# A change to a kernel

A Trainium2 kernel in Tile. Each change is traced through the code before it is run; then its result is given, and at the end why.

## The inputs

From the reference program:

~~~python
D_MODEL = 2048
BATCH = 1
SEQ = 256
DEPTH = 1
ATT_HEADS = 16
ATT_KV_HEADS = 2
HEAD_DIM = 64
ATT_WIDTH = ATT_HEADS * HEAD_DIM
KV_WIDTH = ATT_KV_HEADS * HEAD_DIM
GROUP = ATT_HEADS // ATT_KV_HEADS
WINDOW = 128
BLOCK = 128
ROT_DIM = HEAD_DIM // 4
ROPE_THETA = 500000.0
HG_HEADS = 8
HG_EXPAND = 128
HG_HEAD_V = 128
HG_F_WIDTH = HG_HEADS * HG_EXPAND
HG_V_WIDTH = HG_HEADS * HG_HEAD_V
CHUNK = 64
N_LB = DEPTH + 1
FFN_HIDDEN = ((8 * D_MODEL // 3 + 255) // 256) * 256
N_MOD = 6
IN_COLS = ATT_WIDTH + 2 * KV_WIDTH + 2 * HG_F_WIDTH + 2 * HG_V_WIDTH + 2 * D_MODEL
EPS = 1e-6
PLE_DIM = 256
ATT_HEAD_DIM = 64
ATT_WIDTH_2 = D_MODEL // 2
ATT_HEADS_2 = ATT_WIDTH_2 // ATT_HEAD_DIM
BAND_CHUNKS = 9
MAX_REL_DIST = 256
GLA_HEADS = 4
GLA_WIDTH = D_MODEL // 2
GLA_DV = GLA_WIDTH // GLA_HEADS
GLA_KEY_WIDTH = GLA_WIDTH // 2
GLA_DK = GLA_KEY_WIDTH // GLA_HEADS
GLA_GATE_RANK = 16
GLA_GATE_TAU = 16.0
MIX_WIDTH = ATT_WIDTH_2 + GLA_WIDTH
D_FF = 5632
CONV_WIDTH = 3
def setup_inputs(seed=0):
    out = dict(first_inputs(seed))
    for name, value in second_inputs(seed + 1).items():
        if name != "x":
            out[name + "_2"] = value
    return out
def setup_inputs(seed=0):
    import zlib
    import numpy as np
    out = dict(_drawn_inputs(seed))
    spreads = {}
    factors = {'attn_sinks': 2.68,
     'hg_lower_bounds': 3.502,
     'gla_norm_w_2': 3.563,
     'b_ffn_conv_2': 4.668,
     'norm_ple_w_2': 27.221,
     'att_rel_bias_2': 3.854}
    for name, (base, spread) in spreads.items():
        noise = np.random.default_rng([zlib.crc32(name.encode()), seed]).standard_normal(out[name].shape)
        drawn = base * np.exp(spread * noise) if base else spread * noise
        out[name] = __import__('jax').numpy.asarray(drawn.astype(out[name].dtype))
    for name, factor in factors.items():
        out[name] = (out[name] * factor).astype(out[name].dtype)
    return out
~~~

## The kernel

This version passes the check below. Parts that the changes do not touch are left out, as marked.

~~~python
from contextlib import ExitStack
import numpy as np
import concourse.bass as bass
import concourse.tile as tile
from concourse import mybir
F32 = mybir.dt.float32
F32R = mybir.dt.float32r
I32 = mybir.dt.int32
U8 = mybir.dt.uint8
AF = mybir.ActivationFunctionType
ALU = mybir.AluOpType
AX = mybir.AxisListType
PSUM = bass.MemoryType.PSUM
D = 2048
T = 256
KD = D // 128
FF = 5632
EPS = 1e-6
PARTS = ((0, 10), (10, 10), (20, 12), (32, 12))
COLS = (4, 4, 4, 2, 1, 1)
COLS_DOWN = (4, 4, 4, 2, 2)
NEG = -1.0e30
def _r(a, n):
    return list(range(a, a + n))
# ... lines 25 to 31 stand in the diff
    out = []
    for pi, (t0, nt) in enumerate(PARTS):
        for i in range(nt // 2):
            c = 128 * (t0 + 2 * i)
            out.append((f"{name}u{t0 // 2 + i}", w_up, _r(c, 256) + _r(FF + c, 256), _r(0, KD), "A"))
        out += _split(f"{name}d{pi}_", w_down, _r(t0, nt), COLS_DOWN if pi == len(PARTS) - 1 else (4, 4, 4, 4))
    return out
def _groups():
    g = []
    al = _r(0, KD)
    def w1(name, c, n, form="A"):
        g.append((name, "w_in", _r(c, n), al, form))
# ... lines 44 to 78 stand in the diff
    return g
def _half_units():
    hus = []
    for gi, (name, w, cols, kts, form) in enumerate(_groups()):
        if form == "S":
            for kt in kts:
                for h in range(2):
                    hus.append((gi, [kt], (1024 * h, 1024 * h + 1024), kt == 0, kt == KD - 1))
            continue
        nk = 1024 // len(cols)
        for a in range(0, len(kts), nk):
            hus.append((gi, kts[a:a + nk], (0, len(cols)), a == 0, a + nk >= len(kts)))
    return hus
def _pack_weights(inputs):
    groups, hus = _groups(), _half_units()
    out = np.empty((len(hus) // 2, 128, 2048), np.float32)
    mats = {}
    for i, (gi, kts, rng, _, _) in enumerate(hus):
        name, w, cols, _, _ = groups[gi]
# ... lines 98 to 111 left out
        for j, kt in enumerate(kts):
# ... lines 113 to 115 left out
_VECS = [
    ("b_ada", 96), ("g_pre_mix", 16), ("g_post_mix", 16), ("g_pre_ffn", 16), ("g_post_ffn", 16),
    ("hg_lower_bounds", 16), ("hg_norm", 1), ("norm_mix_w_2", 16), ("b_gla_gate_2", 4),
    ("gla_norm_w_2", 2), ("norm_ffn_w_2", 16), ("w_ffn_conv_2", 264), ("b_ffn_conv_2", 88),
    ("norm_ple_w_2", 16), ("final_norm_w_2", 16),
]
_VOFF = {}
_o = 0
for _n, _c in _VECS:
    _VOFF[_n] = _o
# ... lines 126 to 131 stand in the diff
    f = np.arange(256)
    ident = np.eye(128, dtype=np.float32)
    ones = np.ones((128, 128), np.float32)
# ... lines 135 to 191 left out
        self.slots = {}
# ... lines 193 to 197 left out
class Model:
    def __init__(self, ctx, tc, ins, out, dbg=None):
        self.tc, self.nc, self.ins, self.out, self.dbg = tc, tc.nc, ins, out, dbg
        pool = lambda name, bufs, **k: ctx.enter_context(tc.tile_pool(name=name, bufs=bufs, **k))
        self.cst = pool("cst", 1)
        self.s4 = pool("s4", 24)
# ... lines 204 to 214 left out
        self.sg = {}
# ... lines 216 to 218 left out
    def t(self, tag="t", shape=(128, 256), dt=F32, **k):
        return self.tp.tile(list(shape), dt, tag=tag, name=self.nm(tag), **k)
    def m(self, tag, shape, dt=F32, bufs=1):
        return self.mp.tile(list(shape), dt, tag=tag, name=self.nm(tag), bufs=bufs)
    def slot(self, name, dt=F32):
        return self.s4.tile([128, 1024], dt, tag="s4", name=self.nm(name))
    def f32s(self, name):
        return Tiles(self, name, 256)
# ... lines 227 to 230 left out
    def act(self, out, in_, func=AF.Copy, **k):
        self.nc.scalar.activation(out=out, in_=in_, func=func, **k)
    def tt(self, out, a, b, op):
        self.nc.vector.tensor_tensor(out=out, in0=a, in1=b, op=op)
    def add(self, out, a, b):
        self.tt(out, a, b, ALU.add)
    def mul(self, out, a, b):
        self.tt(out, a, b, ALU.mult)
    def sub(self, out, a, b):
        self.tt(out, a, b, ALU.subtract)
    def ts(self, out, a, s1, op0, s2=None, op1=None):
        if op1 is None:
            self.nc.vector.tensor_scalar(out=out, in0=a, scalar1=s1, scalar2=None, op0=op0)
        else:
            self.nc.vector.tensor_scalar(out=out, in0=a, scalar1=s1, scalar2=s2, op0=op0, op1=op1)
    def stt(self, out, a, s, b, op0, op1):
        self.nc.vector.scalar_tensor_tensor(out=out, in0=a, scalar=s, in1=b, op0=op0, op1=op1)
    def mm(self, out, lhsT, rhs, start=True, stop=True):
        self.nc.tensor.matmul(out, lhsT, rhs, start=start, stop=stop, skip_group_check=True)
    def vcol(self, name, i):
        o = _VOFF[name] + i
        return self.vec[:, o:o + 1]
    def vcols(self, name, i, n):
        o = _VOFF[name] + i
        return self.vec[:, o:o + n]
# ... lines 256 to 259 left out
    def splits(self, dst, kts, srcs):
        for kt, s in zip(kts, srcs):
            self.act(dst[kt][:, 0:256], s)
# ... lines 263 to 272 stand in the diff
        sq = self.t()
        self.act(sq, ps, AF.Sqrt, scale=1.0 / dim, bias=self.eps)
        self.nc.vector.reciprocal(out, sq)
    def first_norm(self, c1):
        self.crow = [self.slot("crow") for _ in range(2)]
        sq = []
        for i in range(4):
            sq.append(self.slot("sq"))
            self.act(sq[i], self.xt.slots[i].rearrange("p k c -> p (k c)"), AF.Square)
            r = self.misc()
            j = 512 * (i % 2)
            self.mm(r, self.ones[0:1, :], c1[i // 2][0:1, j:j + 512])
# ... lines 285 to 296 left out
    def setup(self):
# ... lines 298 to 309 left out
        self.ident, self.ones = cf[:, 0:128], cf[:, 128:256]
# ... lines 311 to 318 left out
        self.mod = self.cst.tile([128, 96], F32, name="mod")
        self.rstd = self.cst.tile([128, 256], F32, name="rstd")
# ... lines 321 to 336 left out
    def x(self, kt):
        return self.xt[kt]
    def plan(self):
        self.groups, self.hus = _groups(), _half_units()
        self.gidx = {g[0]: i for i, g in enumerate(self.groups)}
        gstart = {}
        for i, h in enumerate(self.hus):
            if h[2]:
                gstart[self.groups[h[0]][0]] = i
        at = {}
        def spread(units, a, b):
            for n, u in enumerate(units):
                i = a + (b - a) * n // len(units)
                at.setdefault(i, []).append(u)
        for kt in range(KD):
            at[2 * kt] = [kt, 16 + kt]
# ... lines 353 to 358 stand in the diff
            if st and i % 2 == 0:
                self.seq += [("p", i), ("p", i + 1)]
            self.seq += [("a", u) for u in at.get(i, [])]
            if st and i % 2 == 0:
                self.seq.append(("t", i // 2))
            self.seq += [] if st else [("p", i)]
            self.seq.append(("h", i))
            if st and i % 2:
                self.seq.append(("u", i // 2))
        self.loads = []
        for kind, i in self.seq:
            if kind == "a":
                self.loads.append((kind, i))
            elif kind == "h" and i % 2 == 0:
                self.loads.append((kind, i // 2))
        self.lp = self.early = self.flying = self.sp = 0
        self.raw, self.conv = {}, {}
        self.cv_done = 0
        self.hd = {}
# ... lines 378 to 386 stand in the diff
                for n in range(2):
                    self.nc.sync.dma_start(r[n], self.ins["ada"][i, :, 1024 * n:1024 * n + 1024])
            else:
# ... lines 390 to 392 left out
                t = self.rawp.tile([128, 2048], F32, tag="raw", name=self.nm("raw"))
                self.nc.sync.dma_start(t, self.ins["ada" if kind == "a" else "w"][i])
                r = [t[:, 0:1024], t[:, 1024:2048]]
            self.raw[(kind, i)] = r
            self.lp += 1
    def do_ada(self, u):
        r = self.raw.pop(("a", u))
        acc = self.m("adac", (128, 1), bufs=4)
# ... lines 401 to 407 stand in the diff
    def conv_high(self, i):
        r = self.raw[("h", i // 2)][i % 2]
# ... lines 410 to 420 left out
    def convert_to(self, i):
        while self.cv_done <= min(i, len(self.hus) - 1) and self.sp < len(self.seq):
            kind, k = self.seq[self.sp]
# ... lines 424 to 437 left out
    def do_mm(self, i):
        gi, kts, rng, first, last = self.hus[i]
        name, _, cols, allk, form = self.groups[gi]
# ... lines 441 to 464 left out
        for f, c0, nb in sub:
            for b in range(nb):
                ps = bank[n]
                n += 1
                for j, kt in enumerate(kts):
                    st = first and j == 0
                    en = last and j == len(kts) - 1
                    xt = rt[kt]
# ... lines 473 to 490 left out
    def later(self, d, fn, *a):
        self.pending.append([d, lambda: fn(*a)])
    def bg_step(self):
# ... lines 494 to 500 left out
        while self.bgq:
            kind = self.bgq[0][0]
# ... lines 503 to 518 left out
    def run(self):
        self.plan()
        self.setup()
        for i, (gi, kts, rng, first, last) in enumerate(self.hus):
            self.convert_to(i)
            name, form = self.groups[gi][0], self.groups[gi][4]
# ... lines 525 to 529 left out
            if name == "p0" and kts[0] == 4:
# ... lines 531 to 533 left out
            if last:
                self.after(name, self.gps)
            self.bg_step()
# ... lines 537 to 543 stand in the diff
                self.ensure(lambda: self.att_done == 8)
            self.rhs = self.attn
        elif pre == "yh":
            if name == "yh0":
                self.ensure(lambda: self.hg_done == 8)
            self.rhs = self.ohl
        elif name == "o0":
# ... lines 551 to 554 left out
        elif name == "o3":
            self.split_p()
        elif name == "pp0":
            self.rhs = self.phl
        elif name == "fu0":
            self.pre_ffn()
# ... lines 561 to 567 stand in the diff
            pass
        elif name == "p0":
            self.ensure(lambda: self.att2_done >= 4)
            self.rhs = self.yhl
        elif name == "su0" or name == "pg0":
            self.h = self.hn
            self.rhs = self.h
# ... lines 575 to 580 stand in the diff
        if first:
            self.act(acc, src, AF.Square)
        else:
            sq = self.t()
            self.act(sq, src, AF.Square)
            self.add(acc, acc, sq)
    def col_sum(self, acc):
        r = self.misc()
        self.mm(r[:, 0:256], self.ones, acc)
        return r[:, 0:256]
    def start_tile(self, kt):
# ... lines 592 to 595 left out
        G = self.G[:, kt:kt + 1]
# ... lines 597 to 602 left out
        self.act(h, n, AF.Identity, scale=G, bias=self.mod[:, kt:kt + 1])
# ... lines 604 to 613 left out
        self.act(h, n, AF.Identity, scale=G, bias=shift)
# ... lines 615 to 628 left out
    def rope_tables(self, pos):
# ... lines 630 to 641 left out
        for _ in range(4):
# ... lines 643 to 677 left out
        self.ts(self.cos, self.cos, self.rm, ALU.mult, self.rm1, ALU.add)
    def rope(self, src, dst):
        r = self.misc()
        self.mm(r[:, 0:256], self.rot, src)
        a = self.t()
        self.mul(a, r[:, 0:256], self.sin)
        b = self.t()
        self.mul(b, src, self.cos)
        self.add(dst, a, b)
    def af_q(self, rest, ps):
        j = int(rest)
# ... lines 689 to 703 stand in the diff
            for tt in range(2):
                self.nc.tensor.transpose(r[:, 128 * tt:128 * tt + 128], v[:, 128 * tt:128 * tt + 128], self.ident)
            self.act(self.vn.rearrange("p a b -> p (a b)"), r[:, 0:256])
        def g():
            r = self.misc()
            self.mm(r[:, 0:256], self.swap, self.kr[0])
# ... lines 710 to 724 left out
    def softmax_exp(self, lm, w, nh, sink=None):
        if sink is not None:
            self.act(w[:, 1, :], w[:, 1, :], AF.Exp)
        for h in range(nh):
            for t in range(2):
                sl = lm[:, h, 0:256] if t == 0 else lm[:, h, 256:384]
# ... lines 731 to 752 left out
    def attention1(self, i):
# ... lines 754 to 757 left out
        for e in range(2):
# ... lines 759 to 761 left out
            q = self.qT[i][64 * e:64 * e + 64, :]
            self.mm(r[:, 0:256], q[:, 128:256], kk)
            self.mm(r[:, 256:384], q[:, 0:128], kk[:, 0:128], False)
            ttr(lm[:, e, 0:256], r[:, 0:256], self.band, 0.125, -3.0e38, ALU.add, ALU.max, mx[:, 2 * e:2 * e + 1])
            ttr(lm[:, e, 256:384], r[:, 256:384], self.band[:, 128:256], 0.125, -3.0e38, ALU.add, ALU.max,
# ... lines 767 to 769 left out
        self.softmax_exp(lm, w, 2, sink)
        yield
        self.softmax_den(w, sink)
# ... lines 773 to 779 stand in the diff
        def vfun(e, tt):
            g = (2 * i + e) // 8
            return self.vn[:, tt, 64 * g:64 * g + 64]
        self.pv(PT, vfun, self.attn[i])
        self.att_done += 1
        if self.dbg and i == 7:
            for n in range(4):
                self.dbg(f"attn{n}", self.attn.slots[n])
    def af_st(self, rest, ps):
        self.fT = self.f32s("fT")
        self.iv = [self.slot("iv").rearrange("p (a c) -> p a c", a=2) for _ in range(2)]
# ... lines 791 to 808 left out
    def hgrn(self, h):
        sig, q = self.fT[h], self.qh[h]
        ST = self.ST[h % 2]
        X = self.m("X", (128, 512), bufs=4)
        F = self.m("F1", (128, 256))
        self.act(F, sig, AF.Identity, scale=self.omlb[:, h:h + 1], bias=self.lb[:, h:h + 1])
# ... lines 815 to 819 left out
        def up(X, F, m):
# ... lines 821 to 826 left out
            G = self.m(f"F{2 * m}", (128, n))
# ... lines 828 to 902 left out
        sq = self.t()
# ... lines 904 to 912 left out
        self.mul(osb, osb, rs)
        if self.dbg and h == 7:
            for n in range(2):
                self.dbg(f"oh{n}", self.fT.slots[n])
# ... lines 917 to 919 left out
        self.hg_done += 1
    def af_ga(self, rest, ps):
# ... lines 922 to 928 stand in the diff
            self.mg = self.f32s("mg")
        for b in range(4):
            self.mul(self.mg[4 * j + b], ps[b], self.sg[b])
    def af_g(self, rest, ps):
        j = int(rest)
# ... lines 934 to 936 left out
        for b in range(4):
            self.act(self.gate[4 * j + b], ps[b], AF.Sigmoid)
            self.gates.append(4 * j + b)
    def hg_out(self, h):
        g = self.gate[h]
        self.stt(g, self.fT[h], self.vcol("hg_norm", 0), g, ALU.mult, ALU.mult)
        self.split(self.ohl, h, g)
    def af_yh(self, rest, ps):
        j = int(rest)
        if j == 0:
            self.mhl = self.hls("mhl")
        ws = []
# ... lines 949 to 955 stand in the diff
    def y_sum(self, kt, y):
        if kt == 0:
            self.acc = self.m("k1", (128, 256), bufs=5)
# ... lines 959 to 977 stand in the diff
            kt = self.kt0 + b
            if self.kt0 >= 14:
                self.y_sum(kt, self.ys[kt])
            else:
# ... lines 982 to 997 stand in the diff
    def split_p(self):
        self.phl = self.hls("phl")
        self.splits(self.phl, [0, 1], [self.pT[:, kt, :] for kt in range(2)])
    def warm(self, func):
        w = self.m("warm", (128, 1))
        self.act(w, self.one, func)
    def af_pp(self, rest, ps):
# ... lines 1005 to 1033 stand in the diff
        n = self.ys
        hh = {}
        pair = lambda p: range(2 * p, 2 * p + 2) if p < KD // 2 else ()
        def norm(p):
            for kt in pair(p):
                self.mul(n[kt], self.x(kt), self.rstd)
        def modulate(p):
            for kt in pair(p):
                hh[kt] = self.t()
                self.act(hh[kt], n[kt], AF.Identity, scale=self.G[:, kt:kt + 1], bias=self.mod[:, 48 + kt:49 + kt])
# ... lines 1044 to 1047 left out
        def stage(p):
# ... lines 1049 to 1061 left out
    def af_fu(self, rest, ps):
# ... lines 1063 to 1066 left out
        ss = [self.lin(ps[b], self.t("sum", bufs=4)) for b in range(4)]
        def f():
            for b in range(2):
                self.act(ss[b], ss[b], AF.Silu)
            for b in range(2):
                self.mul(ss[b], ss[b], ss[2 + b])
        def g():
            for b in range(2):
                self.hid_put(2 * i + b, ss[b])
        self.later(1, f)
        self.later(2, g)
    def af_fd(self, rest, ps):
        pi = int(rest.split("_")[0])
# ... lines 1080 to 1085 stand in the diff
        for b in range(self.nb):
            y = self.ys[self.kt0 + b]
            ss[b] = self.lin(ps[b], y if pi == 0 else self.t("sum", bufs=4))
        for b in range(self.nb):
            kt = self.kt0 + b
            y = self.ys[kt]
            if end and self.kt0 == 14:
                self.add(y, y, ss[b])
                self.y_sum(kt, y)
            elif pi:
                self.later(1, self.add, y, y, ss[b])
                if end:
                    self.later(2, self.y_sum, kt, y)
    def post_ffn(self):
        self.y_rstd()
        self.new_h()
        def high(p):
            for kt in range(2 * p, 2 * p + 2) if p < KD // 2 else ():
# ... lines 1104 to 1127 stand in the diff
        d, g = self.hn[kt], self.vcol(gname, kt)
        self.act(d[:, 0:256], self.x(kt), AF.Copy, scale=g)
        self.h_low(gname, kt)
    def h_low(self, gname, kt):
        d, g = self.hn[kt], self.vcol(gname, kt)
        self.stt(d[:, 256:512], self.x(kt), g, d[:, 0:256].bitcast(F32), ALU.mult, ALU.subtract)
    def x_square(self, kt):
        if kt == 0:
            self.acc = self.m("k1", (128, 256), bufs=5)
        self.square_to(self.acc, self.x(kt), kt == 0)
    def x_rstd(self):
        self.rstd_from(self.col_sum(self.acc), D, self.rstd)
    def rstd_natural(self):
        r = self.misc()
        for tt in range(2):
            self.nc.tensor.transpose(r[:, 128 * tt:128 * tt + 128], self.rstd[:, 128 * tt:128 * tt + 128], self.ident)
        self.nc.vector.tensor_copy(self.rnat, r[:, 0:256].rearrange("p (a b) -> p a b", a=2)[:, :, 0])
    def rmul(self, out, s, scale=None):
        if scale is None:
# ... lines 1147 to 1168 stand in the diff
        self.later(4, self.rmul, self.glr, self.glr)
    def af_vg(self, rest, ps):
        j = int(rest)
        if j == 0:
            self.vg = []
            self.og = self.f32s("og")
        self.vg.append(self.slot("vg").rearrange("p (a c) -> p a c", a=2))
        self.bgq += [["gla", self.gla(h)] for h in range(2 * j, 2 * j + 2)]
        for tt in range(2):
            self.act(self.vg[j][:, tt, :], ps[tt], AF.Copy, scale=self.rnat[:, tt:tt + 1])
    def gla(self, h):
# ... lines 1180 to 1189 left out
        self.act(b, b, AF.Exp, scale=-1.0)
# ... lines 1191 to 1203 left out
        self.act(ls, ls, AF.Exp, scale=1.0 / 16.0)
# ... lines 1205 to 1210 left out
        X = E[:, 256:512]
# ... lines 1212 to 1248 left out
        sq = self.m("X", (128, 512), bufs=4)
# ... lines 1250 to 1256 left out
        self.act(rs, r[:, 0:256], AF.Sqrt, scale=1.0 / 256, bias=self.eps)
# ... lines 1258 to 1260 left out
        for e in range(2):
            self.mul(self.og[2 * h + e], self.og[2 * h + e], rs)
        if self.dbg and h == 3:
            for n in range(2):
                self.dbg(f"og{n}", self.og.slots[n])
        self.gla_done += 1
# ... lines 1267 to 1277 stand in the diff
            self.yhl = self.hls("yhl")
            self.att2_done = 0
            self.bias = {}
            self.bias_load(0)
            self.bias_load(1)
        va = self.slot("va").rearrange("p (a c) -> p a c", a=2)
        for tt in range(2):
            self.act(va[:, tt, :], ps[tt], AF.Copy, scale=self.rnat[:, tt:tt + 1])
        self.bgq += [["att2", self.attention2(j, i, self.qa[i], self.ka[i], va)] for i in range(4)]
# ... lines 1287 to 1296 left out
    def attention2(self, j, i, qt, kt, va):
# ... lines 1298 to 1326 left out
        def vfun(e, tt):
            c = 64 * (2 * i + e)
            return va[:, tt, c:c + 64]
        self.pv(PT, vfun, self.yhl[4 * j + i])
        self.att2_done += 1
        if self.dbg and self.att2_done == 8:
            for n in range(4):
                self.dbg(f"ya2_{n}", self.yhl.slots[n])
    def af_rg(self, rest, ps):
        j = int(rest)
        if j == 0:
            self.ensure(lambda: self.gla_done == 4)
# ... lines 1339 to 1346 stand in the diff
        for b in (0, 2):
            self.later(4 + b // 2, self.splits, self.yhl, [8 + 4 * j + b, 9 + 4 * j + b], ss[b:b + 2])
    def x_tile(self, kt, s, gname):
        self.add(self.x(kt), self.x(kt), s)
        self.later(1, self.h_tile, gname, kt)
        self.later(2 + kt % 4, self.x_square, kt)
    def af_p(self, rest, ps):
        if self.kt0 == 0:
            self.new_h()
        for b in range(self.nb):
            kt = self.kt0 + b
# ... lines 1358 to 1363 left out
    def af_su(self, rest, ps):
# ... lines 1365 to 1367 left out
        ss = [self.lin(ps[c], self.t("sum", bufs=4)) for c in range(4)]
# ... lines 1369 to 1372 left out
        def w1():
            for c in range(4):
                u = self.m("X", (128, 512), bufs=4)[:, 0:258]
                us.append(u)
                self.nc.gpsimd.memset(u[:, 0:2], 0.0)
                self.rmul(u[:, 2:258], ss[c])
        def w2():
            for c in range(4):
                a = self.t("sg", bufs=4)
                aa.append(a)
                self.act(a, us[c][:, 2:258], AF.Identity, scale=self.vcol("w_ffn_conv_2", 176 + bi[c]),
                         bias=self.vcol("b_ffn_conv_2", bi[c]))
        def w3():
# ... lines 1386 to 1402 left out
    def af_sd(self, rest, ps):
        end = int(rest.split("_")[0]) == len(PARTS) - 1
        if end and self.kt0 == 0:
            self.new_h()
            self.pps = self.f32s("pp")
            for a in range(4):
                self.pps[4 * a]
                self.nc.sync.dma_start(self.pps.slots[a], self.scr[a].rearrange("p (k t) -> p k t", k=4))
        for b in range(self.nb):
            kt = self.kt0 + b
            s = self.lin(ps[b], self.t("sum", bufs=4))
            if end:
                self.later(1, self.x_tile, kt, s, "norm_ple_w_2")
            else:
                self.later(1, self.add, self.x(kt), self.x(kt), s)
        if end and kt == KD - 1:
            self.later(7, self.x_rstd)
            if self.dbg:
# ... lines 1421 to 1450 stand in the diff
        Model(ctx, tc, ins, out, dbg).run()
def kernel(**inputs):
# ... lines 1453 to 1456 left out
    for name, a in _pack(inputs).items():
        arrays[f"in_{name}_dram"] = a
        args[name] = nc.dram_tensor(f"in_{name}_dram", a.shape, mybir.dt.from_np(a.dtype), kind="ExternalInput").ap()
    out = nc.dram_tensor("out_0_dram", (128, KD, T), F32, kind="ExternalOutput").ap()
# ... lines 1461 to 1465 left out
~~~

## The check

Each version is built for the chip and then run in the instruction-level simulator with its race detector on. The run must end, and the outputs must be finite and agree with the reference within bounds. A version can fail by a data race, a semaphore race, a deadlock, NaN or inf, wrong values, a read of memory that it has not written, or a refusal by the build. The simulator fills memory that was never written with NaN and refuses most reads of bytes that still belong to an earlier tile. Tile gives a tile its slot at its first write; tiles of one tag take their slots in the order in which the code first writes them, while other ready work may be reordered; a deadlock over slots is found when the kernel is built.

## Change 1, to the kernel above

~~~diff
--- before.py
+++ after.py
@@ -25,7 +25,7 @@
 def _split(name, w, kts, blocks):
     out, c = [], 0
     for j, n in enumerate(blocks):
-        out.append((f"{name}{j}", w, _r(128 * c, 128 * n), kts, "A"))
+        out.append((f"{name}{j}", w, _r(128 * c, 128 * n), kts, "A" if n == 4 else "C"))
         c += n
     return out
 def _ffn(name, w_up, w_down):
@@ -44,35 +44,36 @@
     w1("st", 2304, 1024, "S")
     g[-1][2].extend(_r(3328, 1024))
     w1("qh0", 1280, 512, "C")
-    w1("q0", 0, 512)
-    w1("q1", 512, 512)
-    w1("kv", 1024, 256)
+    w1("q0", 0, 512, "C")
+    w1("q1", 512, 512, "C")
+    w1("kv", 1024, 256, "C")
     w1("qh1", 1792, 512, "C")
     w1("g0", 4352, 512, "C")
     for j in range(4):
         w1(f"ga{j}", 5376 + 512 * j, 512, "C")
         g.append((f"ya{j}", "w_attn_proj", _r(512 * j, 512), _r(0, 8), "C"))
     w1("g1", 4864, 512, "C")
-    for j in range(4):
-        w1(f"gh{j}", 7424 + 512 * j, 512, "C")
-        g.append((f"yh{j}", "w_hgrn_proj", _r(512 * j, 512), _r(0, 8), "C"))
+    for j in range(5):
+        if j < 4:
+            w1(f"gh{j}", 7424 + 512 * j, 512, "C")
+        if j > 0:
+            g.append((f"yh{j - 1}", "w_hgrn_proj", _r(512 * (j - 1), 512), _r(0, 8), "C"))
     g += _split("o", "w_out", al, COLS)
     for j in range(4):
         g.append((f"pp{j}", "w_ple_proj_2", _r(512 * j, 512), _r(0, 2), "C"))
     g += _ffn("f", "w_ffn_in", "w_ffn_out")
     def w2(name, c, n, form="A"):
         g.append((name, "w_in_2", _r(c, n), al, form))
-    w2("kg", 3584, 512)
-    w2("qg", 3072, 512)
+    w2("qk", 3072, 1024, "C")
     w2("lr", 6144, 128)
     w2("vg0", 4096, 512, "B")
     w2("vg1", 4608, 512, "B")
     for j in range(2):
-        w2(f"ka{j}", 1024 + 512 * j, 512)
-        w2(f"qa{j}", 512 * j, 512)
+        w2(f"ka{j}", 1024 + 512 * j, 512, "C")
+        w2(f"qa{j}", 512 * j, 512, "C")
         w2(f"va{j}", 2048 + 512 * j, 512, "B")
-    w2("rg0", 5120, 512)
-    w2("rg1", 5632, 512)
+    w2("rg0", 5120, 512, "C")
+    w2("rg1", 5632, 512, "C")
     g += _split("p", "w_out_2", _r(0, 4) + _r(8, 8) + _r(4, 4), COLS)
     g += _ffn("s", "w_ffn_up_2", "w_ffn_down_2")
     g += _split("pg", "w_ple_gate_2", al, COLS)
@@ -126,6 +127,9 @@
     _o += _c
 NV = _o
 EARLY = 4
+LATE = 20
+CHUNKS = ((0, 4), (4, 4), (8, 4), (12, 2), (14, 2))
+OUTS = ((0, 2), (2, 2), (4, 4), (8, 4), (12, 4))
 LEVELS = (1, 2, 4, 8, 16, 32)
 def _consts():
     p = np.arange(128)
@@ -263,10 +267,13 @@
         for kt, s in zip(kts, srcs):
             self.sub(dst[kt][:, 256:512], s, dst[kt][:, 0:256].bitcast(F32))
     def lin(self, ps, out=None):
+        if out is None:
+            out = self.t()
+        if self.form == "C":
+            self.act(out, ps)
+            return out
         lo = self.t("lo", bufs=2)
         self.act(lo, ps[:, 256:512])
-        if out is None:
-            out = self.t()
         self.add(out, ps[:, 0:256], lo)
         return out
     def rstd_from(self, ps, dim, out):
@@ -353,6 +360,7 @@
         nb = gstart["pp0"] - 8
         spread(_r(32, 48), gstart["q0"], nb)
         spread(_r(80, 16), gstart["fu1"], gstart["fu11"])
+        self.late = [u for i in range(gstart["yh0"] + LATE, nb) for u in at.get(i, []) if u >= 32]
         self.seq = []
         for i in range(len(self.hus)):
             st = i < 2 * KD
@@ -378,9 +386,9 @@
     def load_ahead(self):
         while self.lp < len(self.loads):
             kind, i = self.loads[self.lp]
-            early = kind == "a" and i < 32
+            early = kind == "a" and (i < 32 or i in self.late)
             if early:
-                if self.early >= EARLY:
+                if self.early >= (EARLY if i < 32 else 2):
                     return
                 self.early += 1
                 r = [self.slot("ada") for _ in range(2)]
@@ -401,7 +409,7 @@
         ttr = self.nc.vector.tensor_tensor_reduce
         ttr(r[0], r[0], self.crow[0], 1.0, self.vcol("b_ada", u), ALU.mult, ALU.add, acc)
         ttr(r[1], r[1], self.crow[1], 1.0, acc, ALU.mult, ALU.add, self.mod[:, u:u + 1])
-        if u < 32:
+        if u < 32 or u in self.late:
             self.early -= 1
         else:
             self.flying -= 1
@@ -537,7 +545,7 @@
         self.finish()
     def before(self, name):
         pre = name.rstrip("0123456789_")
-        if pre in ("q", "kv", "qh", "ga", "g", "gh", "fu", "su", "kg", "qg", "lr", "vg", "ka", "qa", "va", "rg", "pg"):
+        if pre in ("q", "kv", "qh", "ga", "g", "gh", "fu", "su", "qk", "lr", "vg", "ka", "qa", "va", "rg", "pg"):
             self.rhs = self.h
         if pre == "ya":
             if name == "ya0":
@@ -561,7 +569,7 @@
             self.rhs = self.h
         elif pre in ("fd", "sd"):
             self.rhs = self.hid
-        elif name == "kg":
+        elif name == "qk":
             self.post_ffn()
             self.rhs = self.h
         elif name == "rg0":
@@ -575,6 +583,7 @@
     def after(self, name, ps):
         pre = name.rstrip("0123456789_")
         self.kt0 = self.groups[self.gidx[name]][2][0] // 128
+        self.form = self.groups[self.gidx[name]][4]
         self.nb = len(self.groups[self.gidx[name]][2]) // 128
         getattr(self, "af_" + pre)(name[len(pre):], ps)
     def square_to(self, acc, src, first):
@@ -689,15 +698,16 @@
         if j == 0:
             self.qT = self.f32s("qT")
         for b in range(4):
-            self.lin(ps[b], self.qT[4 * j + b])
+            self.act(self.qT[4 * j + b], ps[b])
         for b in range(4):
             q = self.qT[4 * j + b]
             self.later(1 + b, self.rope, q, q)
     def af_kv(self, rest, ps):
         self.kr = [self.m("k1", (128, 256), bufs=5) for _ in range(2)]
         self.vn = self.m("k1", (128, 256), bufs=5).rearrange("p (a b) -> p a b", a=2)
-        k = self.lin(ps[0], self.t("sum", bufs=4))
-        v = self.lin(ps[1], self.t("sum", bufs=4))
+        k, v = self.t("sum", bufs=4), self.t("sum", bufs=4)
+        self.act(k, ps[0])
+        self.act(v, ps[1])
         def f():
             self.rope(k, self.kr[0])
             r = self.misc()
@@ -773,7 +783,7 @@
         for e in range(2):
             for t, sl in ((0, lm[:, e, 0:256]), (1, lm[:, e, 256:384])):
                 c = 2 * e + t
-                self.act(sl, sl, AF.Copy, scale=w[:, 3, c:c + 1])
+                self.ts(sl, sl, w[:, 3, c:c + 1], ALU.mult)
         yield
         PT = self.p_transpose(lm)
         yield
@@ -922,7 +932,12 @@
         for b in range(4):
             self.sg[b] = self.t("sg", bufs=4)
             self.act(self.sg[b], ps[b], AF.Sigmoid)
-    af_gh = af_ga
+    def af_gh(self, rest, ps):
+        j = int(rest)
+        if j == 0:
+            self.gh = self.f32s("gh")
+        for b in range(4):
+            self.act(self.gh[4 * j + b], ps[b], AF.Sigmoid)
     def af_ya(self, rest, ps):
         j = int(rest)
         if j == 0:
@@ -949,7 +964,7 @@
         for b in range(4):
             w = self.t("sum", bufs=4)
             ws.append(w)
-            self.mul(w, ps[b], self.sg[b])
+            self.mul(w, ps[b], self.gh[4 * j + b])
             self.later(1, self.add, w, w, self.mg[4 * j + b])
         for b in (0, 2):
             self.later(2 + b // 2, self.splits, self.mhl, [4 * j + b, 4 * j + b + 1], ws[b:b + 2])
@@ -959,19 +974,24 @@
             self.ysq = []
         if kt < 12:
             self.square_to(self.acc, y, kt == 0)
-            return
-        sq = self.t("sg", bufs=4)
-        self.act(sq, y, AF.Square)
-        self.ysq.append(sq)
+        else:
+            sq = self.t("sg", bufs=4)
+            self.act(sq, y, AF.Square)
+            self.ysq.append(sq)
+        self.act(y, y, AF.Copy, scale=self.gg[:, kt:kt + 1])
+    def gains(self, gate0, gname):
+        self.gg = self.m("gg", (128, 16))
+        self.mul(self.gg, self.mod[:, gate0:gate0 + 16], self.vcols(gname, 0, 16))
     def y_rstd(self):
         r = self.misc()[:, 0:256]
         self.mm(r, self.ones, self.acc, True, False)
         for n, sq in enumerate(self.ysq):
-            self.mm(r, self.ones, sq, False, n == 3)
+            self.mm(r, self.ones, sq, False, n == len(self.ysq) - 1)
         self.rstd_from(r, D, self.rstd)
     def af_o(self, rest, ps):
         if self.kt0 == 0:
             self.ys = self.f32s("y")
+            self.gains(32, "g_post_mix")
         for b in range(self.nb):
             self.lin(ps[b], self.ys[self.kt0 + b])
         for b in range(self.nb):
@@ -982,16 +1002,12 @@
                 self.later(2 + b // 2, self.y_sum, kt, self.ys[kt])
         if self.kt0 == 8:
             self.later(4, self.warm, AF.Sqrt)
-    def residual(self, gate0, gname, kts):
-        if kts[0] == 0:
-            self.gg = self.m("gg", (128, 16))
-            self.mul(self.gg, self.mod[:, gate0:gate0 + 16], self.vcols(gname, 0, 16))
-        ws = {}
-        for n, kt in enumerate(kts):
-            for k in kts[:2] if n == 0 else kts[n + 1:n + 2]:
-                ws[k] = self.t()
-                self.mul(ws[k], self.ys[k], self.rstd)
-            self.stt(self.x(kt), ws.pop(kt), self.gg[:, kt:kt + 1], self.x(kt), ALU.mult, ALU.add)
+    def residual(self, kts):
+        a, n = kts[0], len(kts)
+        y = self.ys.slots[a // 4][:, a % 4:a % 4 + n, :]
+        x = self.xt.slots[a // 4][:, a % 4:a % 4 + n, :]
+        self.tt(y, y, self.rstd.unsqueeze(1).to_broadcast([128, n, 256]), ALU.mult)
+        self.add(x, x, y)
     def load_p(self):
         self.pT = self.m("lm", (128, 2, 256), bufs=2)
         self.nc.sync.dma_start(self.pT, self.ins["p"])
@@ -1005,29 +1021,38 @@
         j = int(rest)
         if j == 0:
             self.y_rstd()
+        if j < 3:
+            self.pp_out(j, ps)
+        else:
+            self.pp_last = ps
+        if j == 0:
+            for a, n in CHUNKS:
+                self.residual(_r(a, n))
+            self.G = self.m("G", (128, 16))
+            self.stt(self.G, self.mod[:, 64:80], 1.0, self.vcols("g_pre_ffn", 0, 16), ALU.add, ALU.mult)
+            self.xsq = {}
+        else:
+            self.x1_squares(j - 1)
+            if self.dbg and j == 3:
+                for i in range(4):
+                    self.dbg(f"x1_{i}", self.xt.slots[i])
+    def pp_out(self, j, ps):
         st = self.slot("pps").rearrange("p (k t) -> p k t", k=4)
         for b in range(4):
             self.act(st[:, b, :], ps[b])
         self.nc.sync.dma_start(self.scr[j].rearrange("p (k t) -> p k t", k=4), st)
-        if j == 0:
-            self.residual(32, "g_post_mix", _r(0, KD))
-            self.G = self.m("G", (128, 16))
-            self.stt(self.G, self.mod[:, 64:80], 1.0, self.vcols("g_pre_ffn", 0, 16), ALU.add, ALU.mult)
-            self.xsq = {}
-        else:
-            self.x1_squares(_r(4 * j - 4, 4))
-            if self.dbg and j == 3:
-                for i in range(4):
-                    self.dbg(f"x1_{i}", self.xt.slots[i])
-    def x1_squares(self, kts):
-        for kt in kts:
-            self.xsq[kt] = self.t("sg", bufs=4)
-            self.act(self.xsq[kt], self.x(kt), AF.Square)
+    def x1_squares(self, i):
+        a, n = CHUNKS[i]
+        sq = self.slot("sq").rearrange("p (k c) -> p k c", c=256)
+        self.act(sq[:, 0:n, :], self.xt.slots[a // 4][:, a % 4:a % 4 + n, :], AF.Square)
+        for k in range(n):
+            self.xsq[a + k] = sq[:, k, :]
     def pre_ffn(self):
         r = self.misc()
+        self.x1_squares(3)
+        self.x1_squares(4)
+        self.pp_out(3, self.pp_last)
         for kt in range(KD):
-            if kt not in self.xsq:
-                self.x1_squares([kt])
             self.mm(r[:, 0:256], self.ones, self.xsq[kt], kt == 0, kt == KD - 1)
         self.rstd_from(r[:, 0:256], D, self.rstd)
         self.h = self.hls("h")
@@ -1080,6 +1105,8 @@
         if pi == 0 and self.kt0 == 0:
             self.ys = self.f32s("y")
         end = pi == len(PARTS) - 1
+        if end and self.kt0 == 0:
+            self.gains(80, "g_post_ffn")
         if end and self.kt0 == 8:
             self.later(3, self.warm, AF.Sqrt)
         ss = {}
@@ -1104,24 +1131,24 @@
                 self.act(self.hn[kt][:, 0:256], self.x(kt), AF.Copy, scale=self.vcol("norm_mix_w_2", kt))
         def stage(p):
             if p + 1 < KD // 2:
-                self.residual(80, "g_post_ffn", [2 * p + 2, 2 * p + 3])
+                self.residual([2 * p + 2, 2 * p + 3])
             high(p + 1)
             for kt in range(2 * p, 2 * p + 2):
                 self.h_low("norm_mix_w_2", kt)
-        self.residual(80, "g_post_ffn", [0, 1])
+        self.residual([0, 1])
         high(0)
         for p in range(KD // 2):
             if p < 3:
                 stage(p)
             else:
-                self.later(p - 2, stage, p)
+                self.later(2 * p - 4, stage, p)
         for kt in range(KD):
-            self.later(8 + kt // 2, self.x_square, kt)
-        self.later(17, self.x_rstd)
-        self.later(18, self.rstd_natural)
+            self.later(11 + kt // 2, self.x_square, kt)
+        self.later(20, self.x_rstd)
+        self.later(21, self.rstd_natural)
         self.h = self.hn
         if self.dbg:
-            self.later(18, lambda: [self.dbg(f"x2_{i}", self.xt.slots[i]) for i in range(4)])
+            self.later(21, lambda: [self.dbg(f"x2_{i}", self.xt.slots[i]) for i in range(4)])
     def new_h(self):
         self.hn = self.hls("h")
     def h_tile(self, gname, kt):
@@ -1147,22 +1174,14 @@
             self.mul(out, s, self.rstd)
         else:
             self.stt(out, s, scale, self.rstd, ALU.mult, ALU.mult)
-    def linr(self, ps, out, scale=None, d=1):
-        s = self.lin(ps, self.t("sum", bufs=4))
-        self.later(d, self.rmul, out, s, scale)
-    def af_kg(self, rest, ps):
+    def af_qk(self, rest, ps):
         self.gup = self.slot("gup")[0:16, 0:512]
         self.nc.sync.dma_start(self.gup, self.ins["gup"])
         self.qg, self.kg = self.f32s("qg"), self.f32s("kg")
-        for b in range(4):
-            k = self.kg[b]
-            self.lin(ps[b], k)
-            self.later(12, self.rmul, k, k)
-    def af_qg(self, rest, ps):
-        for b in range(4):
-            q = self.qg[b]
-            self.lin(ps[b], q)
-            self.later(4, self.rmul, q, q, 128.0 ** -0.5)
+        for b in range(8):
+            t = (self.qg if b < 4 else self.kg)[b % 4]
+            self.act(t, ps[b])
+            self.later(6 + b % 4, self.rmul, t, t, 128.0 ** -0.5 if b < 4 else None)
     def af_lr(self, rest, ps):
         self.glr = self.m("k1", (128, 256), bufs=5)
         self.lin(ps[0], self.glr)
@@ -1267,11 +1286,11 @@
     def af_ka(self, rest, ps):
         self.ka = self.f32s("ka")
         for b in range(4):
-            self.linr(ps[b], self.ka[b][:, ::-1])
+            self.rmul(self.ka[b][:, ::-1], ps[b])
     def af_qa(self, rest, ps):
         self.qa = self.f32s("qa")
         for b in range(4):
-            self.linr(ps[b], self.qa[b], 0.125)
+            self.rmul(self.qa[b], ps[b], 0.125)
     def af_va(self, rest, ps):
         j = int(rest)
         if j == 0:
@@ -1339,8 +1358,8 @@
         ss = []
         for b in range(4):
             kt = 4 * j + b
-            s = self.lin(ps[b], self.t("sum", bufs=4))
-            self.later(1, self.rmul, s, s)
+            s = self.t("sum", bufs=4)
+            self.rmul(s, ps[b])
             self.later(2, self.act, s, s, AF.Silu)
             self.later(3 + b // 2, self.stt, s, self.og[kt], self.vcol("gla_norm_w_2", kt % 2), s, ALU.mult, ALU.mult)
             ss.append(s)
@@ -1421,30 +1440,46 @@
                 self.later(7, lambda: [self.dbg(f"x4_{i}", self.xt.slots[i]) for i in range(4)])
     def af_pg(self, rest, ps):
         kts = _r(self.kt0, self.nb)
-        ss = [self.lin(ps[b], self.t("sum", bufs=4)) for b in range(self.nb)]
-        def w1():
+        ss = [self.t("sum", bufs=4) for _ in kts]
+        for s, p in zip(ss, ps):
+            if self.form == "C":
+                self.rmul(s, p)
+            else:
+                self.lin(p, s)
+        def w1(form=self.form):
             for s in ss:
-                self.rmul(s, s)
+                if form != "C":
+                    self.rmul(s, s)
+            for s in ss:
                 self.act(s, s, AF.Sigmoid)
+            if kts[-1] == KD - 1:
+                self.warm(AF.Sqrt)
         def w2():
             for kt, s in zip(kts, ss):
                 self.mul(s, s, self.pps[kt])
+            for kt, s in zip(kts, ss):
                 self.add(self.x(kt), self.x(kt), s)
         def w3():
             if kts[0] == 0:
                 self.acc = self.m("k1", (128, 256), bufs=5)
+                self.ysq = []
             for kt in kts:
-                self.square_to(self.acc, self.x(kt), kt == 0)
-        for d, f in enumerate((w1, w2, w3)):
-            self.later(d + 1, f)
+                x = self.x(kt)
+                if kt < 14:
+                    self.square_to(self.acc, x, kt == 0)
+                else:
+                    self.ysq.append(self.t("sg", bufs=4))
+                    self.act(self.ysq[-1], x, AF.Square)
+                self.act(x, x, AF.Copy, scale=self.vcol("final_norm_w_2", kt))
+        for d, f in zip((1, 2, 2) if kts[0] >= 14 else (1, 2, 3), (w1, w2, w3)):
+            self.later(d, f)
     def finish(self):
         self.bg_drain()
-        self.x_rstd()
-        for i in range(4):
-            for kt in range(4 * i, 4 * i + 4):
-                x = self.x(kt)
-                self.stt(x, x, self.vcol("final_norm_w_2", kt), self.rstd, ALU.mult, ALU.mult)
-            self.nc.sync.dma_start(self.out[:, 4 * i:4 * i + 4, :], self.xt.slots[i])
+        self.y_rstd()
+        for a, n in OUTS:
+            x = self.xt.slots[a // 4][:, a % 4:a % 4 + n, :]
+            self.tt(x, x, self.rstd.unsqueeze(1).to_broadcast([128, n, 256]), ALU.mult)
+            self.nc.sync.dma_start(self.out[:, a:a + n, :], x)
 def build(tc, ins, out, dbg=None):
     with ExitStack() as ctx:
         ctx.enter_context(tc.manual_schedule())
~~~

### Trace

1. The diff, in order.
 - `_split`: form "C" for four-block groups (`o`, `p`, `pg`, and the `fd`/`sd` blocks of 4).
 - `_groups`: `q`, `kv`, `ka`, `qa`, `rg` become "C"; `gh`/`yh` are skewed by one; `kg`+`qg` merge into `qk` with 1024 columns.
 - `LATE`, `CHUNKS`, `OUTS`; `lin` has a "C" branch.
 - `plan`, `load_ahead`, `do_ada`: late ada units use tag `s4`, two units at most.
 - `before`/`after`: `qk`, `self.form`.
 - `af_q`, `af_kv`, softmax scaling: ACT and DVE swaps.
 - `af_gh`: own `gh` tiles (4 slots); `af_yh` reads them.
 - `y_sum`, `gains`, `y_rstd`, `residual`: the gain is folded into y, with a broadcast multiply.
 - `af_pp`, `pp_out`, `x1_squares`, `pre_ffn`: squares move from tag `sg` to `s4`; the last pp PSUM is read later.
 - `post_ffn`: delays; `af_qk`, `af_ka`, `af_qa`, `af_rg`, `af_pg`, `finish`.

2. Form "C" and `lin`. Old `af_q` used `self.lin`, adding `ps[:, 0:256]` and `ps[:, 256:512]`. The unchanged consumers of "C" groups, such as `self.act(st[:, b, :], ps[b])` in pp, read 256 columns once. Does any caller meet a stale form? `self.form` is set in `after` before the `af_` call, and the printed `lin` calls run directly in `af_` bodies. `af_pg` captures it with `def w1(form=self.form)`, so its delayed function is safe. `fu`, `su` and `lr` remain "A".

3. `qk`: len(cols)=1024 gives `nk = 1`, so 16 half units, one kt each. Eight 256-column fp32 outputs total 8 KiB per partition, four banks' worth, the same as four full-bank "A" blocks. The bank selection and the start flags in `do_mm` are left out; nothing printed shows that eight blocks fail.

4. Does every `hn` tile exist before `qk` reads it? Let qk begin at half unit i0. `post_ffn` runs in `before`. Stages 0, 1, 2 run at once, completing kt 0 to 5. Stage 3 has delay 2 for kt 6 and 7, needed at i0+6. Stage 5 has delay 6 for kt 10, needed at i0+10. Stage 7 has delay 10 for kt 14, needed at i0+14. Each is traced in time, whether a delay of d runs d or d-1 steps on.

5. Is rstd written before its users? `self.later(20, self.x_rstd)` is queued at i0. Last x update: stage 6, delay 8; squares have delays 11 to 18. `af_qk` runs at i0+15 with delay 6 to 9, so its first step is i0+21 against i0+20 (or 20 against 19). `lr` has two half units, ends at i0+17, and delay 4 gives the same step 21. `vg0` ends at i0+25, after `rstd_natural` with delay 21. `ka0` ends later still, so its immediate `rmul` sees the new value.

6. In `pg0`, `rmul(s, p)` is immediate too. The last `sd` queues x_rstd with delay 7; `pg0` has eight half units of two kts, so its `after` comes eight steps later. The order holds.

7. Gain folding. `y_sum` squares y first, then runs `self.act(y, y, AF.Copy, scale=self.gg[...])`; a per-partition scale on ACT is legal (the Trainium skill's ScalarE page lists scale as an immediate or a [128,1] pointer). `residual` then gives x + y·gg·rstd, equal to the old `stt`. `gg` for the mixer reads mod 32..47, the first third of the spread from q0 to pp0-8, while o0 ends at pp0-25. For the FFN, mod 80..95 finish by fu11, before the last `fd` part. Second `gains` follows all reads of the first.

8. `y_rstd`: o and fd collect kt 12 to 15, four entries; in `pg`, `kt < 14` leaves two. `n == len(self.ysq) - 1` stops correctly both times. In `finish`, `bg_drain` precedes it. Squares come before the final gain scales x. `OUTS` covers 0-2, 2-4, 4-8, 8-12, 12-16 without crossing a slot.

9. pp squares. `x1_squares(j - 1)` covers chunks 0, 1, 2; `pre_ffn` covers 3 and 4 before the sum over 16 tiles. Not counting `xt`, five `sq` slots, y 4, new h 8, phl 1, crow 2 make 20, plus staging slots that drain by DMA. `pp_last` is read in `before("fu0")`, ahead of fu0's matmuls.

10. gh/yh order: gh0, gh1, yh0, gh2, yh1, gh3, yh2, yh3. `gh[4j..]` is written before yh j reads it. `before` sets rhs to h or ohl each time.

11. Slots (`s4`, 24) at yh. After gh1: crow 2, h 8, ohl 4, mg 4, gh 2 = 20. yh0 frees mg0 and gh0 and adds mhl 2: 20. gh2: 21; yh1: 21; gh3: 22. Whether `xt` lives in this pool is in left-out lines.

12. Late ada units, four slots, on top of 21 give 25. Can this lock? The first unit takes 22 and 23, the second takes 24 and waits for one. The first unit's `do_ada` needs only its own DMA, `crow` and earlier vector work, whose weights precede it in load order; it then frees two. Every waiting unit has a consumable one ahead. The gh3 write follows the last h matmul, so h slots are also coming free.

13. A tighter spot is gh0/gh1, now written before `ensure(lambda: self.hg_done == 8)`. If heads 0 to 3 were unfinished, crow 2, h 8, mg 4, fT 2, qh 2, iv 2, gate 2, ohl 2 already make 24, and a gh write could block ACT ahead of hgrn work. But ya0 already forces attention done, and 44 more ga/ya half units, then g1 and gh0, step the background before gh0 is written. Heads 0 to 3 have probably finished then, freeing halves of fT, qh, iv and gate. The step rate is left out, so this stays open.

14. Operands: `rmul` takes one PSUM input with SBUF rstd, within the VectorE rule of one PSUM tensor input. `self.ts(sl, sl, w[...])` is the same product as before. The broadcast of `rstd` has step 0 in a middle dimension of a read only, which names valid bytes.

15. Weighing: values, delays and gains follow through. The riskiest new accesses are the `gh` and late-ada slots in `s4`; for the ada units, the decrement `self.early -= 1` after an independently runnable `do_ada` closes the loop, while gh0 against unfinished hgrn heads remains possible but unlikely. The forecast is a pass, with a slot deadlock as the main alternative.

Verdict before the run: it passes the check (chance of passing: 68 in 100).

### Result

The version passed the check.

## Why change 1 passed

A near version deadlocked:

~~~text
DeadlockException: Deadlock detected!
Tile gh_1064_6576 (needed by I-6577, InstActivation from kernel.py::235) is waiting for a slot of tag 's4' of pool 's4' (bufs=24); all of that tag's slots are held by ada_1047_6421, ada_1048_6422, ada_1060_6520, ada_1061_6521, crow_25_147, crow_26_148, gh_1011_6169, h_112_435, h_139_570, h_166_705, h_193_840, h_220_975, h_243_1102, h_50_205, h_81_296, mg_732_4288, mg_806_4772, mg_881_5254, mhl_1039_6350, mhl_1042_6383, ohl_572_3277, ohl_671_3896, ohl_926_5566, ohl_943_5661.
[cut]
~~~

From that version to this one (the hunks that bear on the fault; 14 others are left out):

~~~diff
--- before.py
+++ after.py
@@ -129,5 +128,7 @@
 NV = _o
 EARLY = 4
-LATE = 0
+LATE = 20
+CHUNKS = ((0, 4), (4, 4), (8, 4), (12, 2), (14, 2))
+OUTS = ((0, 2), (2, 2), (4, 4), (8, 4), (12, 4))
 LEVELS = (1, 2, 4, 8, 16, 32)
 def _consts():
~~~

The tightest place is tag `s4`, 24 slots, while `gh` and late ada tiles overlap. `self.late` begins at `gstart["yh0"] + LATE`. After `yh0` the live slots are crow 2, h 8, ohl 4, mg 3, gh 1, mhl 2: 20, exactly the message's non-ada holders. The near version has `LATE = 0`, so two ada units (`ada_1047`, `ada_1048`, `ada_1060`, `ada_1061`) filled the other 4, and `gh_1064`, the `gh2` write on ACT, found none.

Likely the ada units could not be freed because their DVE readers stand behind vector work that needs ACT, and ACT was stopped at I-6577; the message names holders, not that chain.

In `plan`, `if h[2]` tests the range tuple, which is never empty, so `gstart["yh0"]` is the last half unit of `yh0`, and `LATE = 20` puts the first late unit's use at the eighth and last half unit of `gh3` (`gh2` 8, `yh1` 4, `gh3` 8). By then the `gh2` and `yh1` writes are past, and the `gh3` write follows the last matmul that reads the eight h slots. How far `load_ahead` runs before use is governed partly by left-out lines. The deciding rule, that a first write needs a free slot of its tag, comes from the message.

On a chip. No chip run of this version is shown, and a pass in the simulator leaves that open.

The trace in hindsight. Steps 11 and 12 found the right place, but step 15 credited the wrong line. False, step 15: "`self.early -= 1` after an independently runnable `do_ada` closes the loop". No hunk shown changes that decrement, and the near version deadlocked; `LATE = 20` is the difference shown. Step 12's "Every waiting unit has a consumable one ahead" overlooks that the waiter can be a `gh` tile on ACT. False, step 13: "44 more ga/ya half units"; from `ya0` on there are 4 + 3 × 12 = 40. False, step 1: "form "C" for four-block groups"; `"A" if n == 4 else "C"` keeps those at "A" and gives "C" to the smaller blocks. So step 6's "In `pg0`, `rmul(s, p)` is immediate too" is false as well: `pg0` is form "A", and its `rmul` runs later in `w1`, which leaves the order safe.

Step 11's 20 after `yh0` matches the message. The pass settles step 13's doubt about `gh0` and `gh1`, and step 3's about eight blocks in left-out `do_mm`. Step 13's step rate rested on unseen lines; step 12's load order stands in the printed `plan`, but how far `load_ahead` runs is partly unseen.

To carry over. When a prefetch borrows slots from a shared tag, count that tag's live tiles at each other first write within the prefetch window, and check whether the borrowed tiles' readers stand behind the engine that would wait. A cap on prefetches in flight does not replace that count.
